# A change to a kernel

A Trainium2 kernel in raw Bass. Each change is traced through the code before it is run; then its result is given, and at the end why.

## The inputs

From the reference program:

~~~python
D_MODEL = 1024
BATCH = 1
SEQ = 1024
DEPTH = 1
DEC_BATCH = 8
DEC_SEQ = 4
PAST_LEN = 2048
PAGE_SIZE = 128
ATT_WIDTH = D_MODEL // 2
CONV_WIDTH = D_MODEL - ATT_WIDTH
DIFF_HEAD_DIM = 64
ATT_V_DIM = 2 * DIFF_HEAD_DIM
N_ATT_HEADS = ATT_WIDTH // ATT_V_DIM
IN_COLS = 3 * ATT_WIDTH + 2 * CONV_WIDTH
CONV_K = 31
N_BUCKETS = 32
MAX_DISTANCE = 128
N_MEM = 256
N_X_HEADS = 4
X_HEAD_DIM = D_MODEL // N_X_HEADS
D_FF = ((8 * D_MODEL + 3 * 256 - 1) // (3 * 256)) * 256
Q_BLOCK = 128
RMS_EPS = 1e-6
LN_EPS = 1e-5
ATT_SCALE = DIFF_HEAD_DIM ** -0.5
X_SCALE = X_HEAD_DIM ** -0.5
kernel_name = "hymba_diffattn_conformer_step"
~~~

The reference program's inputs, by name, type and shape:

~~~text
x_prompt: float32 [1, 1024, 1024]
x_sample: float32 [8, 4, 1024]
mem_prompt: float32 [1, 256, 1024]
cache_k: float32 [1, 160, 128, 4, 128]
cache_v: float32 [1, 160, 128, 4, 128]
state_conv: float32 [1, 8, 30, 512]
cache_mem_k: float32 [1, 8, 256, 4, 256]
cache_mem_v: float32 [1, 8, 256, 4, 256]
page_table: int32 [8, 16]
rel_bias_table: float32 [32, 4]
norm_mix_pre: float32 [1, 1024]
norm_mix_post: float32 [1, 1024]
w_in: float32 [1, 1024, 2560]
lambda_q1: float32 [1, 64]
lambda_k1: float32 [1, 64]
lambda_q2: float32 [1, 64]
lambda_k2: float32 [1, 64]
subln_g: float32 [1, 128]
dw_w: float32 [1, 31, 512]
dw_b: float32 [1, 512]
conv_ln_g: float32 [1, 512]
conv_ln_b: float32 [1, 512]
beta_att: float32 [1, 512]
beta_conv: float32 [1, 512]
w_out: float32 [1, 1024, 1024]
norm_x_pre: float32 [1, 1024]
norm_x_post: float32 [1, 1024]
w_xq: float32 [1, 1024, 1024]
w_xk: float32 [1, 1024, 1024]
w_xv: float32 [1, 1024, 1024]
w_xo: float32 [1, 1024, 1024]
norm_ffn_pre: float32 [1, 1024]
norm_ffn_post: float32 [1, 1024]
w_gate: float32 [1, 1024, 2816]
w_up: float32 [1, 1024, 2816]
w_down: float32 [1, 2816, 1024]
~~~

## The kernel

This version passes the check below. Parts that the changes do not touch are left out, as marked.

~~~python
import math
from contextlib import ExitStack
import numpy as np
import concourse.bass as bass
from concourse import mybir
F32 = mybir.dt.float32
F32R = mybir.dt.float32r
I32 = mybir.dt.int32
ALU = mybir.AluOpType
ACT = mybir.ActivationFunctionType
AX = mybir.AxisListType
ds = bass.ds
P = 128
D = 1024
TP = 1024
DB, DS = 8, 4
TS = DB * DS
T = TP + TS
KT = D // P
CHUNK = T // 3
NH = 4
CT = 4
CK = 31
PAGES = 16
NBUCKET = 32
NMEM = 256
DFF = 2816
QT = TP // P
ROWS = 8
SC = DB * NH * ROWS
SCALE = 64 ** -0.5
XSCALE = 256 ** -0.5
LAM_INIT = 0.8 - 0.6 * math.exp(0.0)
RMS_EPS, LN_EPS = 1e-6, 1e-5
MASKED = -1e30
GROUPS = [8, 8, 6]
PHASES = [("in", 10), ("out", 4), ("mem", 8), ("xq", 4), ("xo", 4),
# ... lines 38 to 44 left out
ALL_TILES = 2 * _n
VROW = {"mix_pre": 0, "mix_post": 8, "x_pre": 16, "x_post": 24, "ffn_pre": 32, "ffn_post": 40,
        "subln": 48, "dw_b": 49, "ln_g": 53, "ln_b": 57, "b_att": 61, "b_conv": 65}
NVEC = 69
# ... lines 49 to 67 left out
def hymba_step(nc, io):
    ctx = ExitStack()
    with ctx:
        def sem(name):
            return ctx.enter_context(nc.semaphore(name))
        base = (nc.sbuf_base + 31) // 32 * 32
        XB = KT * T * 4
        R1, R2A, R2B, R3 = base, base + 2 * XB, base + 3 * XB, base + 4 * XB
        RW = R3 + XB
        RC = RW + 32768
        TB4 = T * 4
        def at(name, shape, dt, off):
            return nc.alloc_sbuf_tensor_at(name, shape, dt, offset=off)
        XH = at("XH", [P, KT, T], F32R, R1)
        XL = at("XL", [P, KT, T], F32R, R1 + XB)
        H = at("H", [P, KT, T], F32, R2A)
        QK = at("QK", [P, KT, T], F32, R2A)
        Y = at("Y", [P, KT, T], F32, R3)
        HH = at("HH", [P, 8, T], F32R, R2A)
        HL = at("HL", [P, 8, T], F32R, R2B)
        RAW = [at(f"RAW{i}", [P, 8, 256], F32, RW + 8192 * i) for i in range(2)]
        WH = [at(f"WH{i}", [P, 8, P], F32R, RW + 16384 + 4096 * i) for i in range(2)]
        WL = [at(f"WL{i}", [P, 8, P], F32R, RW + 24576 + 4096 * i) for i in range(2)]
        IDENT = at("IDENT", [P, P], F32, RC)
        ONES = at("ONES", [P, P], F32, RC + 512)
        VECS = at("VECS", [P, 72], F32, RC + 1024)
        DW = at("DW", [P, 128], F32, RC + 1312)
        SMALL = at("SMALL", [P, 128], F32, RC + 1824)
        BIAST = at("BIAST", [P, NH, 256], F32, RC + 2336)
        TA = at("TA", [P, T], F32, RC + 2336)
        TB = at("TB", [P, T], F32, RC + 2336 + TB4)
        SB15 = at("SB15", [P, NH, 2, DS], F32, RC + 6432)
        NB = at("NB", [TS, DS, NH], F32, RC + 6560)
        KTOK = at("KTOK", [P, QT, P], F32, RC + 6656)
        SNEW = at("SNEW", [TS, SC], F32, RC + 6656)
        B4 = at("B4", [P, 4, NH * ROWS], F32, RC + 6656 + 1024)
        PM = at("PM", [P, SC], F32, RC + 6656 + 2048)
        QBS = at("QBS", [P, NH * (32 + ROWS)], F32, RC + 6656 + 3072)
        SNR = at("SNR", [P, 2, TS], F32, RC + 6656 + 3712)
        VROWS = at("VROWS", [NVEC, P], F32, R1)
        DWROWS = at("DWROWS", [CK * CT, P], F32, R1 + 512)
        LROWS = at("LROWS", [1, 4, 64], F32, R1 + 1024)
        TAB = at("TAB", [NBUCKET + 1, NH], F32, R1 + 2048)
        HOT = at("HOT", [NBUCKET + 1, 1024], F32, R1 + 2304)
        BVEC = at("BVEC", [NH, 384], F32, R1 + 6400)
        STATE = at("STATE", [120, 2, 512], F32, R1 + 8192)
        XIN = [at(f"XIN{i}", [P, D], F32, R3 + 4096 * i) for i in range(4)]
        XSIN = at("XSIN", [TS, D], F32, R3 + 16384)
        GP = at("GP", [P, CT, CK - 1 + TP], F32, R2B)
        GS = at("GS", [P, CT, DB, CK - 1 + DS], F32, R2B + 16864)
        ST = [at(f"ST{i}", [P, T], F32, R2B + 21216 + TB4 * i) for i in range(2)]
        KNEW = at("KNEW", [TS, 512], F32, R2B + 21216 + 2 * TB4)
        VNEW = at("VNEW", [TS, 512], F32, R2B + 21216 + 2 * TB4 + 2048)
        VTOK = at("VTOK", [P, QT, 512], F32, R3)
        CY = at("CY", [P, CT, T], F32, R3 + 16384)
        PT = at("PT", [P, P], I32, R2B + 21216 + 2 * TB4)[64:65, :]
        OTHER = at("OTHER", [TS, DB], F32, RC + 1824 + 352)
        VS = at("VS", [P, NH, TS], F32, R3 + 33280)
        OSB = at("OSB", [P, P], F32, R3 + 33280)
        PG = at("PG", [P, PAGES, 512], F32, R1)
        SD = at("SD", [P, 2, PAGES * P], F32, R1 + 32768)
        CNEW = at("CNEW", [P, CT, TS], F32, R1 + 36864)
        CTOK = at("CTOK", [TS, 2, 512], F32, R1 + 32768)
        KTS = [at(f"KTS{i}", [P, 512], F32, R1 + 49152 + 2048 * i) for i in range(2)]
        VST = [at(f"VST{i}", [P, 8, 32], F32, R1 + 49152 + 1024 * i) for i in range(2)]
        OB = at("OB", [P, 512], F32, R1 + 51200)
        PB = [at("PB0", [P, 2, TP], F32, R1 + 53248), at("PB1", [P, 2, TP], F32, R2B + 21216)]
        WT = at("WT", [P, QT, P], F32, R1 + 61440)
        QZ = at("QZ", [P, 2, P], F32, R1 + 65536)
        QB = at("QB", [P, DB, NH, ROWS], F32, R1 + 66560)
        def norm_scratch(tag, off, off2):
            t = [at(f"{tag}{i}", [P, T], F32, off + TB4 * i) for i in range(4)]
            u = [at(f"{tag}t{i}", [P, T], F32, off2 + TB4 * i) for i in range(2)]
            return t + u
        N0 = [None] + [at(f"N0{i}", [P, T], F32, R3 + 20480 + TB4 * i) for i in range(3)] \
            + [at(f"N0t{i}", [P, T], F32, R2B + 21216 + TB4 * i) for i in range(2)]
        NM = norm_scratch("NM", R2B + 16384, RC + 2336)
        MG = [at(f"MG{i}", [P, T], F32, R2B + 21216 + TB4 * i) for i in range(2)] \
            + [at(f"MGt{i}", [P, T], F32, RC + 2336 + TB4 * i) for i in range(2)]
        SEL = at("SEL", [P, NH, P], F32, R3)
        MRAW = at("MRAW", [P, 2, D], F32, R2B + 8192)
        KMT = at("KMT", [P, KT, NMEM], F32, R2B)
        VM = at("VM", [P, 2, D], F32, R2B + 8192)
        MH = at("MH", [P, KT, NMEM], F32R, R1)
        ML = at("ML", [P, KT, NMEM], F32R, R1 + 8192)
        VMT = at("VMT", [P, KT, NMEM], F32, R1 + 16384)
        KMTOK = at("KMTOK", [P, 2, D], F32, R1 + 24576)
        CKV = [at(f"CKV{i}", [P, 2, D], F32, R1 + 8192 * i) for i in range(2)]
        Q2S = [at(f"Q2S{i}", [P, KT, P], F32, R1 + 16384 + 4096 * i) for i in range(2)]
        XP = [at(f"XP{i}", [P, NH, NMEM], F32, R1 + 24576 + 4096 * i) for i in range(2)]
        XPT = [at(f"XPT{i}", [P, 8, P], F32, R1 + 32768 + 4096 * i) for i in range(2)]
        CKT = [at(f"CKT{i}", [P, 2, NMEM], F32, R1 + 40960 + 2048 * i) for i in range(2)]
        XS = at("XS", [P, NMEM], F32, R1 + 45056)
        OX = at("OX", [P, NMEM], F32, R1 + 46080)
        YZ = at("YZ", [P, KT, DB * (TS + DS)], F32, R1 + 49152)
        PTZ = at("PTZ", [P, 2, NH, DB * (TS + DS)], F32, R1 + 58368)
        HST = [at(f"HST{i}", [P, KT, P], F32, R1 + 4096 * i) for i in range(2)]
        OUTS = [at(f"OUTS{i}", [P, D], F32, R1 + 8192 + 4096 * i) for i in range(2)]
        PS = ctx.enter_context(nc.psum_tensor("PS", [P, 8, 512], F32))
        PSF = PS[:, :, :].rearrange("p b n -> p (b n)")
        hD = nc.dram_tensor("h_spill", (P, KT * T), F32, kind="Internal").ap()
        bD = nc.dram_tensor("bias_rows", (NH, P, 384), F32, kind="Internal").ap()
        EPS, LEPS = SMALL[:, 0:1], SMALL[:, 1:2]
        NLAM = SMALL[:, 2:3]
        LAMW = SMALL[0:1, 4:12]
        GATT = SMALL[:, 12:16]
# ... lines 174 to 177 left out
        RAT = [SMALL[:, 36 + i:37 + i] for i in range(2)]
        DMX, DMXN = SMALL[:, 40:42], SMALL[:, 42:44]
        DNM, DSUM, DSUMN, DRS = (SMALL[:, 80 + 2 * i:82 + 2 * i] for i in range(4))
        XMX = [SMALL[:, 44 + 4 * i:48 + 4 * i] for i in range(2)]
        XNM = [SMALL[:, 52 + 4 * i:56 + 4 * i] for i in range(2)]
        XSUM = [SMALL[:, 60 + 4 * i:64 + 4 * i] for i in range(2)]
        XRS = [SMALL[:, 68 + 4 * i:72 + 4 * i] for i in range(2)]
        XMXS, XNMS, XSUMS, XRSS = (SMALL[:, 76 + i:77 + i] for i in range(4))
        def vec(name, i=0):
            c = VROW[name] + i
            return VECS[:, c:c + 1]
        def bc3(ps_first):
            return PS[:, ps_first:ps_first + 3, 0:CHUNK]
        def slot(h, qb):
            return QT * h + QT - 1 - qb
        def groups(qb):
            return [(0, min(4, qb + 1))] + ([(4, qb + 1)] if qb >= 4 else [])
        def group0(h, qb):
            return 12 * h + (2 * (QT - 1 - qb) if qb >= 4 else 8 + 3 - qb)
        PAGE_BANK = [5, 5, 5, 4, 4, 4, 5, 5]
        def own_columns(ap):
            return ap.rearrange("p c (b w) -> p c b w", w=TS + DS)[:, :, :, 0:DS]
        def tok3(ap):
            return ap.rearrange("p (c n) -> p c n", c=3)
# ... lines 202 to 206 left out
        AHEAD_RAW, AHEAD = 4, 2
# ... lines 208 to 211 left out
        set_pe = sem("set_pe")
        set_v = sem("set_v")
        set_a = sem("set_a")
        bvec_out = sem("bvec_out")
        bias_in = sem("bias_in")
        pt_in = sem("pt_in")
        x_in = [sem(f"x_in{i}") for i in range(4)]
        xs_in = sem("xs_in")
        x_turned = sem("x_turned")
        x_taken_a = sem("x_taken_a")
        x_taken_v = sem("x_taken_v")
        h_spilled = sem("h_spilled")
        h_back = sem("h_back")
        def norm_sems(tag):
            steps = ([] if tag == "mix" else ["y_summed", "y_root", "y_scaled", "h_new", "h_new_v"]) \
                + ([] if tag == "end" else ["squared", "summed", "root"]) + (["scaled"] if tag == "mix" else [])
            return {n: sem(f"{tag}_{n}") for n in steps}
# ... lines 229 to 232 left out
        IN = {"mix": 0, "out": KT, "x": 2 * KT, "xo": 3 * KT, "ffn": 4 * KT}
        OF = {"mix": n_mix, "x": n_x, "ffn": n_ffn}
# ... lines 235 to 286 left out
        YN = {"out": 0, "xo": KT, "d2": 2 * KT}
# ... lines 288 to 321 left out
        SET_BVEC, SET_ALL = 7, 12
        SM_NEG, SM_ALL = 9, 13
        SM_EXP, SM_TURNED = 4, 12
        DEC_ALL = 5
        MGP_VAR, MGP_HEAD, MGP_WIDE = 1, 1 + CT, 1 + CT + NH
        MGA_ROOT, MGA_HEAD, MGA_ROOTH = CT + 1, CT + 1, CT + NH + 2
        MGV_INV, MGV_INVH = CT + 1, 2 * CT + 2
        WIDE_BANK, WIDE_AFTER = (3, 0, 3, 3), (0, 0, 1, 3)
        XSM_ALL = 9
        STORED_MIXER, OUT_STORES = 6, 7
        @block.sync
        def _(sp):
            def pair_in(p, slot, halves, first=False):
                if not first:
                    sp.wait_ge(split_done, 2 * p - 2 + AHEAD_RAW)
                for dst, src in halves:
                    sp.dma_start(dst, src).then_inc(raw_landed[slot], 16)
            def columns(w, slot, col):
                rows = w.rearrange("(k p) n -> p k n", p=P)
                kt = w.shape[0] // P
                return [(RAW[slot][:, a:b, :], rows[:, a:b, ds(col, 256)])
                        for a, b in ((0, kt // 2), (kt // 2, kt))]
            def two(w, slot, col0, w1, col1):
                return [(RAW[slot][:, :, 128 * n:128 * n + 128],
                         x.rearrange("(k p) n -> p k n", p=P)[:, :, ds(c, 128)])
                        for n, (x, c) in enumerate(((w, col0), (w1, col1)))]
            def stream(w, name, col=0):
                with sp.Fori(0, PAIRS[name] // 2) as i:
                    for s in range(2):
                        pair_in(PAIR0[name] + 2 * i + s, s, columns(w, s, col + 512 * i + 256 * s))
            w_in = io["w_in"][0]
            for t in range(4):
                sp.dma_start(XIN[t][:, :], io["x_prompt"][0, P * t:P * t + P, :]).then_inc(x_in[t], 16)
            sp.dma_start(XSIN[:, :], io["x_sample"].rearrange("b t d -> (b t) d")).then_inc(xs_in, 16)
            GA, GG = 3 * 512, 4 * 512
            for p in range(2):
                pair_in(p, p, two(w_in, p, GA + P * p, w_in, GG + P * p), first=True)
            for t in range(4, 8):
                sp.wait_ge(x_turned, t - 3)
                sp.dma_start(XIN[t - 4][:, :], io["x_prompt"][0, P * t:P * t + P, :]).then_inc(x_in[t - 4], 16)
            for p in range(2, 4):
                pair_in(p, p % 2, two(w_in, p % 2, GA + P * p, w_in, GG + P * p))
# ... lines 364 to 372 left out
            def page_in(cache, b, j):
                page = sp.value_load(PT[:, ds(PAGES * b + j, 1)], min_val=0, max_val=n_pages - 1)
                src = cache[0].rearrange("n s h d -> n s (h d)")[ds(page, 1), :, :].rearrange("n s d -> (n s) d")
                sp.dma_start(PG[:, j, :], src).then_inc(pg_in[j], 16)
# ... lines 377 to 412 left out
        def _(pool):
            def store(dst, src, s=outs):
                pool.dma_start(dst, src).then_inc(s, 16)
# ... lines 416 to 422 left out
            pool.memset(LEPS, LN_EPS).then_inc(ones_ok, 1)
            pool.wait_ge(set_v, SET_BVEC)
            pool.dma_start(bD, BVEC[:, :].unsqueeze(1).to_broadcast([NH, P, 384])).then_inc(bvec_out, 16)
            pool.wait_ge(bvec_out, 16)
            pool.dma_start(BIAST[:, :, :], bass.AP(tensor=bD.tensor, offset=127,
                                                   ap=[[383, P], [384 * P, NH], [1, 256]])).then_inc(bias_in, 16)
            pool.wait_ge(x_taken_a, QT + 1)
            pool.wait_ge(x_taken_v, QT)
            pool.dma_start(hD, H[:, :, :].rearrange("p k t -> p (k t)")).then_inc(h_spilled, 16)
            pool.wait_ge(x_turned, QT + 1)
            pool.wait_ge(in_lo, IN["mix"] + KT)
            pool.memset(CY[:, :, :], 0.0).then_inc(ones_ok, 1)
# ... lines 435 to 475 left out
            def residual(norm, first=False):
                if first:
                    pool.wait_ge(h_back, 16)
                for k in range(0, KT, 2):
                    pool.wait_ge(norm["y_scaled"], k + 1)
                    pool.tensor_tensor(H[:, k, :], H[:, k, :], Y[:, k, :], ALU.add).then_inc(norm["h_new"], 1)
# ... lines 482 to 524 left out
        def _(act):
            def copy(dst, src, **kw):
                return act.activation(dst, src, ACT.Copy, **kw)
            def load(dst, src, s=rows_in):
                act.dma_start(dst, src).then_inc(s, 16)
# ... lines 530 to 535 left out
                v = io[name][0].rearrange("(k p) -> k p", p=P)
                load(VROWS[VROW[key]:VROW[key] + v.shape[0], :], v)
            load(DWROWS[:, :], io["dw_w"][0].rearrange("j (c p) -> (j c) p", p=P))
            for n, name in enumerate(("lambda_q1", "lambda_k1", "lambda_q2", "lambda_k2")):
                load(LROWS[:, n, :], io[name])
            load(HOT[:, :], io["hot"][:, 0:1024])
            load(TAB[0:NBUCKET, :], io["rel_bias_table"])
            load(OTHER[:, :], io["other"])
            load(PT, io["page_table"].rearrange("b n -> (b n)").unsqueeze(0), pt_in)
            for a in range(2):
                load(STATE[:, a, :], io["state_conv"][0, 4 * a:4 * a + 4].rearrange("b t c -> (b t) c"), state_in)
            act.wait_ge(set_v, 3)
            act.activation(LAMW[:, 2:4], LAMW[:, 0:2], ACT.Exp).then_inc(set_a, 1)
            with act.Fori(0, 2) as i:
                for j in range(4):
                    act.wait_ge(x_turned, 4 * i + j + 1)
                    copy(H[:, 0:4, ds(512 * i + P * j, P)], PS[:, 2 * j, :].rearrange("p (k t) -> p k t", t=P))\
                        .then_inc(x_taken_a, 1)
            act.wait_ge(x_turned, QT + 1)
            copy(H[:, :, TP:T], PS[:, 0, 0:KT * TS].rearrange("p (k t) -> p k t", t=TS)).then_inc(x_taken_a, 1)
            def root(dst, src, s, width=D, eps=EPS):
                act.activation(dst, src, ACT.Sqrt, scale=1.0 / width, bias=eps).then_inc(s, 1)
            def pre_norm(norm, scratch, joined=True):
                r, sq, pr = scratch[1], scratch[2:4], scratch[4:6]
                for k in range(KT):
                    if joined:
                        act.wait_ge(norm["h_new" if k % 2 == 0 else "h_new_v"], k // 2 + 1)
                    if k >= 2:
                        act.wait_ge(norm["summed"], k - 1)
                    act.activation(sq[k % 2][:, :], H[:, k, :], ACT.Square).then_inc(norm["squared"], 1)
                act.wait_ge(norm["summed"], KT)
                root(tok3(r[:, :]), bc3(3), norm["root"])
                for k in range(KT):
                    act.wait_ge(norm["scaled"], k + 1)
                    copy(XH[:, k, :], pr[k % 2][:, :]).then_inc(in_hi, 1)
            def late_norm(norm, scratch, gain):
                sq = scratch[2:4]
                for k in range(KT):
                    act.wait_ge(norm["h_new" if k % 2 == 0 else "h_new_v"], k // 2 + 1)
                    if k >= 2:
                        act.wait_ge(norm["summed"], k - 1)
                    act.activation(sq[k % 2][:, :], H[:, k, :], ACT.Square).then_inc(norm["squared"], 1)
                    act.activation(XH[:, k, :], H[:, k, :], ACT.Identity, scale=vec(gain, k)).then_inc(in_hi, 1)
                act.wait_ge(norm["summed"], KT)
                root(tok3(TB[:, :]), bc3(3), norm["root"])
            def post_norm(norm, scratch):
                act.wait_ge(norm["y_summed"], 1)
                root(tok3(scratch[0][:, :]), bc3(0), norm["y_root"])
            act.wait_ge(x_taken_v, QT)
            act.wait_ge(x_taken_a, QT + 1)
            act.wait_ge(ones_ok, 4)
            act.wait_ge(set_v, SET_ALL)
            act.wait_ge(bvec_out, 16)
            pre_norm(n_mix, N0, joined=False)
            act.wait_ge(ones_ok, 5)
            for c in range(CT):
                act.activation(CY[:, c, :], CY[:, c, :], ACT.Identity, bias=vec("dw_b", c)).then_inc(cy_ok, 1)
            t0 = TILE0["in"]
            with act.Fori(0, CT) as i:
                act.wait_ge(tile_done, t0 + 2 * i + 1 + AHEAD)
                act.wait_ge(glu_done, 2 * i)
                copy(tok3(ST[0][:, :]), bc3(0)).then_inc(psum_free, 1)
                act.wait_ge(tile_done, t0 + 2 * i + 2 + AHEAD)
                act.activation(tok3(ST[1][:, :]), bc3(3), ACT.Sigmoid).then_inc(psum_free, 1)
# ... lines 600 to 632 left out
            def att_exp(h, qb, m):
                r = qb % 2
                n = P * (qb + 1)
                act.wait_ge(negmax, slot(h, qb) + 1)
                act.activation(PB[r][:, m, 0:n], PSF[:, TP * m:TP * m + n], ACT.Exp, bias=NMX2[r][:, m:m + 1],
                               scale=SCALE, accum_out=SUM2[r][:, m:m + 1]).then_inc(p_done, 1)
            def att_take(h, qb):
                s = slot(h, qb)
                for g, (a, b) in enumerate(groups(qb)):
                    act.wait_ge(w_turned, group0(h, qb) + g + 1)
                    if g == 0:
                        act.wait_ge(pv_done, s)
                    copy(WT[:, a:b, :].rearrange("p a t -> p (a t)"), PS[:, 4, 0:P * (b - a)]).then_inc(wt_ok, 1)
                act.wait_ge(pv_done, s + 1)
                act.wait_ge(rsum, s + 1)
                act.wait_ge(o_turned, s)
                copy(OSB[:, :], PS[:, 5, 0:P], scale=RS2[qb % 2][:, 0:1]).then_inc(o_ok, 1)
            def half_pages(batch, half, a, b):
                for j in range(a, b):
                    act.wait_ge(k_turned, PAGES * batch + 8 * half + j + 1)
                    copy(KTS[j % 2][:, :], PS[:, 6 + j % 2, :]).then_inc(k_taken, 1)
# ... lines 654 to 665 left out
            for src, sums in ((SD, DSUM), (SNR, DSUMN)):
                for g in range(2):
                    act.activation(src[:, g, :], src[:, g, :], ACT.Exp, bias=DNM[:, g:g + 1], scale=SCALE,
                                   accum_out=sums[:, g:g + 1]).then_inc(sm_a, 1)
            for c in range(8):
# ... lines 671 to 705 left out
            def take_y(name):
                t1 = TILE0[name]
                with act.Fori(0, KT // 2) as i:
                    for s in range(2):
                        n = 2 * i + s
                        act.wait_ge(y_added, YN[name] + n)
                        act.wait_ge(tile_done, t1 + n + 1 + AHEAD)
                        act.activation(tok3(TA[:, :]), bc3(3 * s), ACT.Square).then_inc(y_squared, 1)
                        copy(tok3(Y[:, ds(n, 1), :].rearrange("p a t -> p (a t)")), bc3(3 * s)).then_inc(psum_free, 1)
# ... lines 715 to 721 left out
            def mem_tile(i, s, dst):
                act.wait_ge(tile_done, t1 + i + s + 1 + AHEAD)
                copy(dst, PS[:, 3 * s, 0:NMEM]).then_inc(psum_free, 1)
# ... lines 725 to 738 left out
            def stage_query(q):
                copy(Q2S[q % 2][:, :, :], Y[:, :, P * q:P * q + P]).then_inc(q2_ok, 1)
            def cross_pair(i, last):
                for s in range(2):
                    q = 2 * i + s
                    act.wait_ge(x_negmax, q + 1)
                    for h in range(NH):
                        act.activation(XP[s][:, h, :], PSF[:, 1024 * s + NMEM * h:1024 * s + NMEM * (h + 1)], ACT.Exp,
                                       bias=XNM[s][:, h:h + 1], scale=XSCALE, accum_out=XSUM[s][:, h:h + 1])\
                            .then_inc(x_p, 1)
# ... lines 749 to 762 left out
            act.wait_ge(xsm_v, 2)
            act.activation(XS[:, :], PS[:, 0, 0:NMEM], ACT.Exp, bias=XNMS, scale=XSCALE, accum_out=XSUMS)\
                .then_inc(xsm_a, 1)
            for k in range(KT):
# ... lines 767 to 796 left out
        def _(dve):
            def split_at(t_base, i4, v):
                slot = (v // 2) % 2
                t = t_base + 4 * i4 + v
                raw = RAW[slot][:, :, P * (v % 2):P * (v % 2) + P]
                dve.wait_ge(raw_landed[slot], 32 * (t_base // 4 + v // 4 + 1) + 32 * i4)
                dve.wait_ge(tile_done, t + 1)
                dve.tensor_copy(WH[v % 2][:, :, :], raw).then_inc(hi_done, 1)
                dve.wait_ge(hi_done, t + 1)
                dve.tensor_tensor(WL[v % 2][:, :, :], raw, WH[v % 2][:, :, :].bitcast(F32), ALU.subtract)\
                    .then_inc(split_done, 1)
            dve.sem_inc(split_done, AHEAD_RAW)
            dve.wait_ge(rows_in, 16 * 20)
            for n in range(2):
                dve.tensor_tensor_reduce(LROWS[:, 2 * n, :], LROWS[:, 2 * n, :], LROWS[:, 2 * n + 1, :], 1.0, 0.0,
                                         ALU.mult, ALU.add, LAMW[:, n:n + 1]).then_inc(set_v, 1)
            dve.memset(TAB[NBUCKET:NBUCKET + 1, :], 1.0).then_inc(set_v, 1)
            dve.wait_ge(set_a, 1)
            dve.tensor_tensor(LAMW[:, 4:5], LAMW[:, 3:4], LAMW[:, 2:3], ALU.subtract).then_inc(set_v, 1)
            dve.wait_ge(set_v, 4)
            dve.tensor_scalar(LAMW[:, 5:6], LAMW[:, 4:5], -LAM_INIT, None, ALU.add).then_inc(set_v, 1)
            dve.wait_ge(set_pe, 2)
            dve.tensor_copy(VECS[:, 0:NVEC], PS[:, 6, 0:NVEC]).then_inc(set_v, 1)
            dve.wait_ge(set_pe, 3)
            dve.tensor_copy(BVEC[:, :], PS[0:NH, 7, 0:384]).then_inc(set_v, 1)
            dve.wait_ge(set_pe, 2)
            dve.tensor_copy(DW[:, 0:CK * CT], PS[:, 6, P:P + CK * CT]).then_inc(set_v, 1)
            dve.wait_ge(set_v, 8)
            dve.wait_ge(set_pe, 4)
            for j in range(2):
                dve.tensor_copy(SB15[:, :, j, :], PS[:, 5, 0:16].rearrange("p (q h) -> p h q", h=NH))
            dve.tensor_copy(NB[:, :, :], PS[0:TS, 5, 16:32].rearrange("p (q h) -> p q h", h=NH))
            dve.tensor_copy(NLAM, PS[:, 5, 32:33]).then_inc(set_v, 1)
            dve.tensor_scalar(GATT, VECS[:, VROW["b_att"]:VROW["b_att"] + NH], vec("subln"), 1.0 - LAM_INIT,
                              ALU.mult, ALU.mult).then_inc(set_v, 1)
            for a in range(2):
                dve.wait_ge(set_pe, 5 + a)
                dve.tensor_copy(GS[:, :, 4 * a:4 * a + 4, 0:CK - 1],
                                PS[:, 4 - a, 0:480].rearrange("p (c b t) -> p c b t", c=CT, b=4)).then_inc(set_v, 1)
            with dve.Fori(0, 2) as i:
                for j in range(4):
                    dve.wait_ge(x_turned, 4 * i + j + 1)
                    dve.tensor_copy(H[:, 4:8, ds(512 * i + P * j, P)],
                                    PS[:, 2 * j + 1, :].rearrange("p (k t) -> p k t", t=P)).then_inc(x_taken_v, 1)
            def pre_norm(name, scratch, gain):
                norm, first = OF[name], IN[name]
                r, pr = scratch[1], scratch[4:6]
                dve.wait_ge(norm["root"], 1)
                dve.reciprocal(r[:, :], r[:, :]).then_inc(inverse, 1)
                dve.wait_ge(inverse, {"mix": 1, "x": 3, "ffn": 5}[name])
                def low(k):
                    dve.wait_ge(in_hi, first + k + 1)
                    dve.tensor_tensor(XL[:, k, :], pr[k % 2][:, :], XH[:, k, :].bitcast(F32), ALU.subtract)\
                        .then_inc(in_lo, 1)
                for k in range(KT):
                    if k >= 2:
                        dve.wait_ge(in_lo, first + k - 1)
                    dve.scalar_tensor_tensor(out=pr[k % 2][:, :], in0=H[:, k, :], scalar=vec(gain, k), in1=r[:, :],
                                             op0=ALU.mult, op1=ALU.mult).then_inc(norm["scaled"], 1)
                    if k >= 1:
                        low(k - 1)
                low(KT - 1)
            def late_norm(norm, name, gain):
                for k in range(KT):
                    dve.wait_ge(in_hi, IN[name] + k + 1)
                    dve.scalar_tensor_tensor(out=XL[:, k, :], in0=H[:, k, :], scalar=vec(gain, k),
                                             in1=XH[:, k, :].bitcast(F32), op0=ALU.mult, op1=ALU.subtract)\
                        .then_inc(in_lo, 1)
                dve.wait_ge(norm["root"], 1)
                dve.reciprocal(TB[:, :], TB[:, :]).then_inc(inverse, 1)
                dve.wait_ge(inverse, {"x": 3, "ffn": 5}[name])
            def post_norm(norm, scratch, gain, spills=16):
                r = scratch[0]
                dve.wait_ge(norm["y_root"], 1)
                dve.reciprocal(r[:, :], r[:, :]).then_inc(inverse, 1)
                dve.wait_ge(inverse, {"mix_post": 2, "x_post": 4, "ffn_post": 6}[gain])
                for k in range(KT):
                    dve.scalar_tensor_tensor(out=Y[:, k, :], in0=Y[:, k, :], scalar=vec(gain, k), in1=r[:, :],
                                             op0=ALU.mult, op1=ALU.mult).then_inc(norm["y_scaled"], 1)
                    for n in ([k - 1] if k % 2 == 0 and k else [k] if k == KT - 1 else []):
                        dve.wait_ge(norm["y_scaled"], n + 1)
                        dve.wait_ge(h_back, spills)
                        dve.tensor_tensor(H[:, n, :], H[:, n, :], Y[:, n, :], ALU.add).then_inc(norm["h_new_v"], 1)
# ... lines 880 to 894 left out
            def conv(j):
                dve.wait_ge(conv_step, 8 * j)
                for c in range(CT):
                    w = DW[:, ds(CT * j + c, 1)]
                    dve.scalar_tensor_tensor(out=CY[:, c, 0:TP], in0=GP[:, c, ds(j, TP)], scalar=w,
                                             in1=CY[:, c, 0:TP], op0=ALU.mult, op1=ALU.add).then_inc(conv_step, 1)
                    y = CY[:, c, TP:T].rearrange("p (b t) -> p b t", t=DS)
                    dve.scalar_tensor_tensor(out=y, in0=GS[:, c, :, ds(j, DS)], scalar=w, in1=y,
                                             op0=ALU.mult, op1=ALU.add).then_inc(conv_step, 1)
# ... lines 904 to 911 left out
            def att_out(h, qb):
                s = slot(h, qb)
                dve.wait_ge(o_turned, s + 1)
                dve.tensor_copy(QK[:, ds(NH + h, 1), P * qb:P * qb + P].rearrange("p a t -> p (a t)"),
                                PS[:, 4, 0:P]).then_inc(att_ok, 1)
# ... lines 917 to 941 left out
            def stage_batch(b):
                dve.tensor_copy(QBS[:, :].rearrange("p (h w) -> p h w", w=32 + ROWS)[:, :, 0:ROWS],
                                QB[:, ds(b, 1), :, :].rearrange("p a h r -> p (a h) r")).then_inc(qbs_ok, 1)
            def scores_out(i, e):
                rows = slice(32 * (e // 2), 32 * (e // 2) + 32)
                for first, last in ((0, 3), (3, 6), (6, 8)):
                    a = 1024 * (e % 2) + P * first
                    w = P * (last - first)
                    dve.wait_ge(s_done, PAGES * 4 * i + 8 * e + last)
                    dve.tensor_copy(SD[rows, ds(i, 1), a:a + w].rearrange("p g n -> p (g n)"),
                                    PS[rows, PAGE_BANK[first], P:P + w]).then_inc(s_taken, 1)
# ... lines 953 to 1039 left out
            def low_conv(c):
                dve.wait_ge(in_hi, IN["out"] + c + 1)
                dve.scalar_tensor_tensor(out=XL[:, NH + c, :], in0=CY[:, c, :], scalar=vec("b_conv", c),
                                         in1=XH[:, NH + c, :].bitcast(F32), op0=ALU.mult, op1=ALU.subtract)\
                    .then_inc(in_lo, 1)
# ... lines 1045 to 1058 left out
                def tile(i, v, ahead):
                    if ahead:
                        split_at(t1, i, v + 2)
                    n = 4 * i + v
                    if accumulate:
                        dst = Y[:, ds(n, 1), :].rearrange("p a t -> p (a t)") if not isinstance(n, int) else Y[:, n, :]
                        dve.wait_ge(tile_done, t1 + n + 1 + AHEAD)
                        dve.tensor_tensor(tok3(dst), bc3(3 * (v % 2)), tok3(dst), ALU.add).then_inc(psum_free, 1)
                    dve.wait_ge(y_squared, YN[name] + n + 1)
                    dve.wait_ge(y_added, YN[name] + n)
                    dve.tensor_tensor(TB[:, :], TB[:, :], TA[:, :], ALU.add).then_inc(y_added, 1)
# ... lines 1070 to 1095 left out
            def cross_weights(q, s):
                dve.wait_ge(xs_done, q + 1)
                sc = PSF[:, 1024 * s:1024 * s + 1024].rearrange("p (h n) -> p h n", h=NH)
                dve.tensor_reduce(XMX[s], sc, AX.X, ALU.max).then_inc(xq_v, 1)
                dve.wait_ge(xq_v, 2 * q + 1)
                dve.tensor_scalar(XNM[s], XMX[s], -XSCALE, None, ALU.mult).then_inc(x_negmax, 1)
                dve.wait_ge(x_p, NH * q + NH)
                dve.reciprocal(XRS[s], XSUM[s]).then_inc(xq_v, 1)
                dve.wait_ge(xq_v, 2 * q + 2)
                dve.tensor_tensor(XP[s][:, :, :], XP[s][:, :, :], XRS[s].unsqueeze(2).to_broadcast([P, NH, NMEM]),
                                  ALU.mult).then_inc(x_pn, 1)
            def cross_out(q, first_token):
                dve.wait_ge(x_pv, q + 1)
                dve.tensor_copy(Y[:, :, ds(first_token, P)],
                                PS[:, 6:8, :].rearrange("p a (k t) -> p (a k) t", t=P)).then_inc(x_out, 1)
# ... lines 1111 to 1198 left out
        def _(pe):
            pe.sem_inc(tile_done, AHEAD)
            def turn(dst, src):
                k = src.shape[0]
                return pe.transpose(dst, src, IDENT[0:k, 0:k])
            def tile(t, u, xh, xl, kt=KT, chunks=3, width=CHUNK):
                pe.wait_ge(split_done, t + 1 + AHEAD_RAW)
                pe.wait_ge(psum_free, t + 1)
                for c in range(chunks):
                    cols = slice(width * c, width * c + width)
                    out = PS[:, 3 * u + c, 0:width]
                    for k in range(kt):
                        pe.matmul(out, WH[u][:, k, :], xh[:, k, cols], start=(k == 0), stop=False)
                        pe.matmul(out, WH[u][:, k, :], xl[:, k, cols], start=False, stop=False)
                        mm = pe.matmul(out, WL[u][:, k, :], xh[:, k, cols], start=False, stop=(k == kt - 1))
                mm.then_inc(tile_done, 1)
            def first_tile(t, xh, xl, arrives, kt=KT, order=None):
                pe.wait_ge(split_done, t + 1 + AHEAD_RAW)
                pe.wait_ge(psum_free, t + 1)
                for n in range(kt):
                    arrives(n)
                    k = order[n] if order else n
                    for c in range(3):
                        cols = slice(CHUNK * c, CHUNK * c + CHUNK)
                        out = PS[:, c, 0:CHUNK]
                        pe.matmul(out, WH[0][:, k, :], xh[:, k, cols], start=(n == 0), stop=False)
                        pe.matmul(out, WH[0][:, k, :], xl[:, k, cols], start=False, stop=False)
                        mm = pe.matmul(out, WL[0][:, k, :], xh[:, k, cols], start=False, stop=(n == kt - 1))
                mm.then_inc(tile_done, 1)
            def input_of(name):
                def wait(k):
                    pe.wait_ge(in_hi, IN[name] + k + 1)
                    pe.wait_ge(in_lo, IN[name] + k + 1)
                return wait
            def project(name, xh, xl, arrives=None, order=None, **kw):
                first = 0
                if arrives is not None:
                    first_tile(TILE0[name], xh, xl, arrives, order=order, **kw)
                    tile(TILE0[name] + 1, 1, xh, xl, **kw)
                    first = 1
                with pe.Fori(first, PAIRS[name]) as i:
                    for u in range(2):
                        tile(TILE0[name] + 2 * i + u, u, xh, xl, **kw)
            pe.wait_ge(ident_ok, 2)
            pe.wait_ge(ones_ok, 1)
            pe.wait_ge(rows_in, 16 * 20)
            turn(PS[:, 6, 0:NVEC], VROWS[:, :]).then_inc(set_pe, 1)
            turn(PS[:, 6, P:P + CK * CT], DWROWS[:, :]).then_inc(set_pe, 1)
            pe.wait_ge(set_v, 5)
            pe.matmul(PS[0:NH, 7, 0:384], TAB[:, :], HOT[:, 0:384], start=True, stop=True).then_inc(set_pe, 1)
            for q in range(DS):
                pe.matmul(PS[:, 5, NH * q:NH * q + NH], HOT[:, 384 + P * q:512 + P * q], TAB[:, :],
                          start=True, stop=True)
                pe.matmul(PS[0:TS, 5, 16 + NH * q:16 + NH * q + NH], HOT[:, 896 + TS * q:896 + TS * q + TS], TAB[:, :],
                          start=True, stop=True)
            pe.matmul(PS[:, 5, 32:33], ONES[0:1, :], LAMW[:, 5:6], start=True, stop=True).then_inc(set_pe, 1)
            pe.wait_ge(state_in, 32)
            for a in range(2):
                for c in range(CT):
                    x = turn(PS[:, 4 - a, 120 * c:120 * c + 120], STATE[:, a, P * c:P * c + P])
                x.then_inc(set_pe, 1)
            pe.wait_ge(set_v, SET_ALL)
            with pe.Fori(0, 2) as i:
                pe.wait_ge(x_taken_a, 4 * i)
                pe.wait_ge(x_taken_v, 4 * i)
                for j in range(4):
                    pe.wait_ge(x_in[j], 16 * i + 16)
                    for k in range(KT):
                        x = turn(PS[:, 2 * j + k // 4, P * (k % 4):P * (k % 4) + P], XIN[j][:, P * k:P * k + P])
                    x.then_inc(x_turned, 1)
            pe.wait_ge(xs_in, 16)
            pe.wait_ge(x_taken_a, QT)
            for k in range(KT):
                x = turn(PS[:, 0, TS * k:TS * k + TS], XSIN[:, P * k:P * k + P])
            x.then_inc(x_turned, 1)
            def sum_over_channels(first, src, start, stop):
                for c in range(3):
                    mm = pe.matmul(PS[:, first + c, 0:CHUNK], ONES[:, :], src[:, CHUNK * c:CHUNK * c + CHUNK],
                                   start=start, stop=stop)
                return mm
            def pre_norm(norm, scratch):
                pe.wait_ge(x_taken_v, QT)
                for k in range(KT):
                    pe.wait_ge(norm["squared"], k + 1)
                    sum_over_channels(3, scratch[2 + k % 2], k == 0, k == KT - 1).then_inc(norm["summed"], 1)
            pre_norm(n_mix, N0)
            t0 = TILE0["in"]
            first_tile(t0, XH, XL, input_of("mix"))
            tile(t0 + 1, 1, XH, XL)
            with pe.Fori(1, CT) as i:
                for u in range(2):
                    tile(t0 + 2 * i + u, u, XH, XL)
            with pe.Fori(0, NH) as i:
                for u in range(2):
                    tile(t0 + 8 + 2 * i + u, u, XH, XL)
                    pe.wait_ge(kv_staged, 2 * i + u + 1)
                    pe.wait_ge(kv_taken, 2 * i + u)
                    for b in range(QT):
                        x = turn(PS[:, 6 + b // 4, P * (b % 4):P * (b % 4) + P], ST[u][:, P * b:P * b + P])
                    x.then_inc(kv_turned, 1)
            with pe.Fori(0, NH // 2) as i:
# ... lines 1300 to 1302 left out
            for h in range(NH):
                turn(PS[0:TS, 6, P * h:P * h + P], QK[:, h, TP:T])
                x = turn(PS[0:TS, 7, P * h:P * h + P], VS[:, h, :])
            x.then_inc(new_turned, 1)
            pe.wait_ge(new_taken, 2)
            pe.wait_ge(cnew_ok, 1)
            for c in range(CT):
                turn(PS[0:CK - 1, 6, P * c:P * c + P], GP[:, c, TP:TP + CK - 1])
                x = turn(PS[0:TS, 7, P * c:P * c + P], CNEW[:, c, :])
            x.then_inc(conv_turned, 1)
            pe.wait_ge(qb_ok, 2)
# ... lines 1314 to 1318 left out
            def scores(h, qb):
                s = slot(h, qb)
                n = P * (qb + 1)
                pe.wait_ge(qz_ok, 2 * s + 2)
                pe.wait_ge(p_done, 2 * s)
                for m in range(2):
                    for a in range(0, n, 512):
                        w = min(512, n - a)
                        x = pe.matmul(PS[:, 2 * m + a // 512, 0:w], QZ[:, m, :],
                                      QK[:, ds(h, 1), a:a + w].rearrange("p a t -> p (a t)"), start=True, stop=True)
                x.then_inc(qk_done, 1)
            def weigh(h, qb, pages_read=None):
# ... lines 1331 to 1334 left out
                def turn_group(g, a, b):
                    pe.wait_ge(wt_ok, g0 + g)
                    for k in range(a, b):
                        x = turn(PS[:, 4, P * (k - a):P * (k - a) + P], PB[qb % 2][:, 0, P * k:P * k + P])
                    x.then_inc(w_turned, 1)
                def values(g, a, b):
                    pe.wait_ge(wt_ok, g0 + g + 1)
                    for k in range(a, b):
                        x = pe.matmul(PS[:, 5, 0:P], WT[:, k, :], VTOK[:, k, ds(P * h, P)],
                                      start=(k == 0), stop=(k == qb))
                    return x
# ... lines 1346 to 1354 left out
            def turn_out(h, qb):
                pe.wait_ge(o_ok, slot(h, qb) + 1)
                turn(PS[:, 4, 0:P], OSB[:, :]).then_inc(o_turned, 1)
            def page_scores(i, e, j):
                b, half = 4 * i + e // 2, e % 2
# ... lines 1360 to 1373 left out
            def key_pages(i, e):
                b, half = 4 * i + e // 2, e % 2
                for j in range(8):
# ... lines 1377 to 1381 left out
                    for h in range(NH):
                        x = turn(PS[:, 6 + j % 2, P * h:P * h + P], PG[:, r, P * h:P * h + P])
                    x.then_inc(k_turned, 1)
                    if j == 0 and e:
# ... lines 1386 to 1400 left out
            pe.wait_ge(k_taken, DB * PAGES)
            turn(PS[:, 6, 0:P], B4[:, :, :].rearrange("p b c -> p (b c)"))
            for g in range(2):
                x = turn(PS[:, 6, P + TS * g:P + TS * g + TS], SNEW[:, P * g:P * g + P])
            x.then_inc(sm_p, 1)
            pe.wait_ge(p_done, 2 * 2 * QT)
# ... lines 1407 to 1410 left out
            for c in range(8):
                pe.wait_ge(sm_a, max(SM_EXP, SM_EXP + c - 1))
                for k in range(4):
                    a = 512 * (c % 4) + P * k
                    x = turn(PS[:, 6 + c % 2, P * k:P * k + P], SD[:, c // 4, a:a + P])
                x.then_inc(sm_p, 1)
            pe.wait_ge(sm_v, 12)
            for g in range(2):
                x = turn(PS[0:TS, 5, P * g:P * g + P], SNR[:, g, :])
            x.then_inc(sm_p, 1)
            pe.wait_ge(sm_v, SM_ALL)
            def value_pages(h, e):
                b, half = e // 2, e % 2
                pe.wait_ge(v_staged, QT * h + e + 1 - 2 * QT)
                for j in range(8):
                    r = 8 * half + j
                    pe.wait_ge(pg_in[r], 16 * DB + 16 * (4 * h - 8 + b) + 16)
                    pe.matmul(PS[32 * b:32 * b + 32, 7, :], VST[half][:, j, :], PG[:, r, :],
                              start=(r == 0), stop=(r == PAGES - 1)).then_inc(v_used, 1)
            with pe.Fori(2, NH) as h:
# ... lines 1431 to 1441 left out
                for n in range(NH):
                    x = turn(PS[:, 6, P * n:P * n + P], OB[:, P * n:P * n + P])
                x.then_inc(ob_turned, 1)
            pe.wait_ge(ob_out, 2)
# ... lines 1446 to 1469 left out
            def post_norm(norm, name):
                pe.wait_ge(y_added, YN[name] + KT)
                sum_over_channels(0, TB, True, True).then_inc(norm["y_summed"], 1)
            pe.wait_ge(mem_in, 16)
            for k in range(KT):
                if k >= 2:
                    pe.wait_ge(mem_lo, k - 1)
                for a in range(2):
                    x = turn(PS[:, 6 + k % 2, P * a:P * a + P], MRAW[:, a, P * k:P * k + P])
                x.then_inc(mem_turned, 1)
            post_norm(n_x, "out")
# ... lines 1481 to 1483 left out
            for n in range(4):
# ... lines 1485 to 1487 left out
                for k in range(KT):
                    x = turn(PS[:, 6 + k // 4, P * (k % 4):P * (k % 4) + P], src[:, k, P * (n % 2):P * (n % 2) + P])
                x.then_inc(memkv_turned, 1)
            pre_norm(n_x, NM)
# ... lines 1492 to 1495 left out
            def cross_scores(q, s):
                pe.wait_ge(q2_ok, q + 1)
                if not isinstance(q, int) or q >= 2:
                    pe.wait_ge(x_p, NH * (q - 1))
                for h in range(NH):
                    for k in range(2):
                        x = pe.matmul(PSF[:, 1024 * s + NMEM * h:1024 * s + NMEM * h + NMEM], Q2S[s][:, 2 * h + k, :],
                                      KMT[:, 2 * h + k, :], start=(k == 0), stop=(k == 1))
                x.then_inc(xs_done, 1)
            def cross_values(q, s):
                pe.wait_ge(x_pn, q + 1)
                pe.wait_ge(x_ptok, q)
                for h in range(NH):
                    for k in range(2):
                        n = 2 * h + k
                        x = turn(PS[:, 4 + n // 4, P * (n % 4):P * (n % 4) + P], XP[s][:, h, P * k:P * k + P])
                x.then_inc(x_pt, 1)
                pe.wait_ge(x_ptok, q + 1)
# ... lines 1514 to 1531 left out
            def memory_scores(n):
                b, h = divmod(n, NH)
                pe.wait_ge(ck_taken, n + 1)
                for d in range(2):
                    x = pe.matmul(PS[32 * h:32 * h + 32, 0, 0:NMEM], YZ[:, 2 * h + d, TS * b:TS * b + TS],
                                  CKT[n % 2][:, d, :], start=(b == 0 and d == 0), stop=(b == DB - 1 and d == 1))
                return x
            for b in range(DB):
                pe.wait_ge(ck_in[b % 2], 16 * (b // 2) + 16)
                for h in range(NH):
# ... lines 1542 to 1544 left out
                    for d in range(2):
                        for a in range(2):
                            c = 2 * h + d
                            x = turn(PS[:, 4 + n % 2, NMEM * d + P * a:NMEM * d + P * a + P],
                                     CKV[b % 2][:, a, P * c:P * c + P])
                    x.then_inc(ck_turned, 1)
# ... lines 1551 to 1554 left out
            for a in range(2):
                x = turn(PS[:, 1, P * a:P * a + P], XS[:, P * a:P * a + P])
            x.then_inc(xsm_p, 1)
            pe.wait_ge(xsm_v, 6)
# ... lines 1559 to 1567 left out
            for a in range(2):
                x = turn(PS[:, 3, P * a:P * a + P], OX[:, P * a:P * a + P])
            x.then_inc(xsm_p, 1)
            project("xo", XH, XL, input_of("xo"))
# ... lines 1572 to 1575 left out
            def hidden_of(first):
                def wait(k):
                    pe.wait_ge(hid_hi, first + k + 1)
                    pe.wait_ge(hid_lo, first + k + 1)
                return wait
# ... lines 1581 to 1586 left out
            with pe.Fori(0, QT // 2) as i:
                for s in range(2):
                    pe.wait_ge(e_staged, 2 * i + s + 1)
                    pe.wait_ge(e_taken, 2 * i)
                    for k in range(KT):
                        x = turn(PS[:, 4 * s + k // 4, P * (k % 4):P * (k % 4) + P], HST[s][:, k, :])
                    x.then_inc(e_turned, 1)
            for k in range(KT):
                x = turn(PS[0:TS, 6 + k // 4, P * (k % 4):P * (k % 4) + P], H[:, k, TP:T])
            x.then_inc(e_turned, 1)
_INS = ["x_prompt", "x_sample", "mem_prompt", "cache_k", "cache_v", "state_conv", "cache_mem_k", "cache_mem_v",
# ... lines 1598 to 1601 left out
_OUTS = [("y_prompt", (1, TP, D)), ("y_sample", (DB, DS, D)), ("k_prompt", (1, 1, TP, NH, P)),
# ... lines 1603 to 1605 left out
def kernel(**inputs):
# ... lines 1607 to 1611 left out
    for name in _INS + ["hot", "other"]:
        a = {"hot": hot, "other": other}[name] if name in ("hot", "other") else np.ascontiguousarray(inputs[name])
        arrays[f"in_{name}"] = a
        io[name] = nc.dram_tensor(f"in_{name}", a.shape, mybir.dt.from_np(a.dtype), kind="ExternalInput").ap()
    for name, shape in _OUTS:
        io[name] = nc.dram_tensor(f"out_{name}", shape, F32, kind="ExternalOutput").ap()
# ... lines 1618 to 1621 left out
~~~

## The check

Each version is built for the chip and then run in the instruction-level simulator with its race detector on. The run must end, and the outputs must be finite and agree with the reference within bounds. A version can fail by a data race, a semaphore race, a deadlock, NaN or inf, wrong values, a read of memory that it has not written, or a refusal by the build. The simulator fills memory that was never written with NaN and refuses most reads of bytes that still belong to an earlier tile.

## Change 1, to the kernel above

~~~diff
--- before.py
+++ after.py
@@ -544,8 +544,6 @@
             load(PT, io["page_table"].rearrange("b n -> (b n)").unsqueeze(0), pt_in)
             for a in range(2):
                 load(STATE[:, a, :], io["state_conv"][0, 4 * a:4 * a + 4].rearrange("b t c -> (b t) c"), state_in)
-            act.wait_ge(set_v, 3)
-            act.activation(LAMW[:, 2:4], LAMW[:, 0:2], ACT.Exp).then_inc(set_a, 1)
             with act.Fori(0, 2) as i:
                 for j in range(4):
                     act.wait_ge(x_turned, 4 * i + j + 1)
@@ -553,6 +551,8 @@
                         .then_inc(x_taken_a, 1)
             act.wait_ge(x_turned, QT + 1)
             copy(H[:, :, TP:T], PS[:, 0, 0:KT * TS].rearrange("p (k t) -> p k t", t=TS)).then_inc(x_taken_a, 1)
+            act.wait_ge(set_v, 3)
+            act.activation(LAMW[:, 2:4], LAMW[:, 0:2], ACT.Exp).then_inc(set_a, 1)
             def root(dst, src, s, width=D, eps=EPS):
                 act.activation(dst, src, ACT.Sqrt, scale=1.0 / width, bias=eps).then_inc(s, 1)
             def pre_norm(norm, scratch, joined=True):
@@ -565,6 +565,8 @@
                     act.activation(sq[k % 2][:, :], H[:, k, :], ACT.Square).then_inc(norm["squared"], 1)
                 act.wait_ge(norm["summed"], KT)
                 root(tok3(r[:, :]), bc3(3), norm["root"])
+                act.wait_ge(bvec_out, 16)
+                act.wait_ge(set_v, SET_ALL)
                 for k in range(KT):
                     act.wait_ge(norm["scaled"], k + 1)
                     copy(XH[:, k, :], pr[k % 2][:, :]).then_inc(in_hi, 1)
@@ -584,8 +586,6 @@
             act.wait_ge(x_taken_v, QT)
             act.wait_ge(x_taken_a, QT + 1)
             act.wait_ge(ones_ok, 4)
-            act.wait_ge(set_v, SET_ALL)
-            act.wait_ge(bvec_out, 16)
             pre_norm(n_mix, N0, joined=False)
             act.wait_ge(ones_ok, 5)
             for c in range(CT):
@@ -806,6 +806,11 @@
                 dve.tensor_tensor(WL[v % 2][:, :, :], raw, WH[v % 2][:, :, :].bitcast(F32), ALU.subtract)\
                     .then_inc(split_done, 1)
             dve.sem_inc(split_done, AHEAD_RAW)
+            with dve.Fori(0, 2) as i:
+                for j in range(4):
+                    dve.wait_ge(x_turned, 4 * i + j + 1)
+                    dve.tensor_copy(H[:, 4:8, ds(512 * i + P * j, P)],
+                                    PS[:, 2 * j + 1, :].rearrange("p (k t) -> p k t", t=P)).then_inc(x_taken_v, 1)
             dve.wait_ge(rows_in, 16 * 20)
             for n in range(2):
                 dve.tensor_tensor_reduce(LROWS[:, 2 * n, :], LROWS[:, 2 * n, :], LROWS[:, 2 * n + 1, :], 1.0, 0.0,
@@ -833,11 +838,6 @@
                 dve.wait_ge(set_pe, 5 + a)
                 dve.tensor_copy(GS[:, :, 4 * a:4 * a + 4, 0:CK - 1],
                                 PS[:, 4 - a, 0:480].rearrange("p (c b t) -> p c b t", c=CT, b=4)).then_inc(set_v, 1)
-            with dve.Fori(0, 2) as i:
-                for j in range(4):
-                    dve.wait_ge(x_turned, 4 * i + j + 1)
-                    dve.tensor_copy(H[:, 4:8, ds(512 * i + P * j, P)],
-                                    PS[:, 2 * j + 1, :].rearrange("p (k t) -> p k t", t=P)).then_inc(x_taken_v, 1)
             def pre_norm(name, scratch, gain):
                 norm, first = OF[name], IN[name]
                 r, pr = scratch[1], scratch[4:6]
@@ -1240,6 +1240,21 @@
                     for u in range(2):
                         tile(TILE0[name] + 2 * i + u, u, xh, xl, **kw)
             pe.wait_ge(ident_ok, 2)
+            with pe.Fori(0, 2) as i:
+                pe.wait_ge(x_taken_a, 4 * i)
+                pe.wait_ge(x_taken_v, 4 * i)
+                for j in range(4):
+                    pe.wait_ge(x_in[j], 16 * i + 16)
+                    for k in range(KT):
+                        x = turn(PS[:, 2 * j + k // 4, P * (k % 4):P * (k % 4) + P], XIN[j][:, P * k:P * k + P])
+                    x.then_inc(x_turned, 1)
+            pe.wait_ge(xs_in, 16)
+            pe.wait_ge(x_taken_a, QT)
+            for k in range(KT):
+                x = turn(PS[:, 0, TS * k:TS * k + TS], XSIN[:, P * k:P * k + P])
+            x.then_inc(x_turned, 1)
+            pe.wait_ge(x_taken_a, QT + 1)
+            pe.wait_ge(x_taken_v, QT)
             pe.wait_ge(ones_ok, 1)
             pe.wait_ge(rows_in, 16 * 20)
             turn(PS[:, 6, 0:NVEC], VROWS[:, :]).then_inc(set_pe, 1)
@@ -1257,20 +1272,6 @@
                 for c in range(CT):
                     x = turn(PS[:, 4 - a, 120 * c:120 * c + 120], STATE[:, a, P * c:P * c + P])
                 x.then_inc(set_pe, 1)
-            pe.wait_ge(set_v, SET_ALL)
-            with pe.Fori(0, 2) as i:
-                pe.wait_ge(x_taken_a, 4 * i)
-                pe.wait_ge(x_taken_v, 4 * i)
-                for j in range(4):
-                    pe.wait_ge(x_in[j], 16 * i + 16)
-                    for k in range(KT):
-                        x = turn(PS[:, 2 * j + k // 4, P * (k % 4):P * (k % 4) + P], XIN[j][:, P * k:P * k + P])
-                    x.then_inc(x_turned, 1)
-            pe.wait_ge(xs_in, 16)
-            pe.wait_ge(x_taken_a, QT)
-            for k in range(KT):
-                x = turn(PS[:, 0, TS * k:TS * k + TS], XSIN[:, P * k:P * k + P])
-            x.then_inc(x_turned, 1)
             def sum_over_channels(first, src, start, stop):
                 for c in range(3):
                     mm = pe.matmul(PS[:, first + c, 0:CHUNK], ONES[:, :], src[:, CHUNK * c:CHUNK * c + CHUNK],
~~~

### Trace

1. The diff in order.
 - Act: the `Exp` on `LAMW` and its `act.wait_ge(set_v, 3)` move below the nine `H` copies.
 - Act `pre_norm`: `bvec_out` 16 and `set_v` `SET_ALL` are now waited on after `root`, before the `XH` writes. The same two waits leave the place before `pre_norm(n_mix, ...)`.
 - DVE: the eight `H[:, 4:8]` copies (odd PSUM banks, `x_taken_v`) move ahead of the setup.
 - PE: the `XIN`/`XSIN` transposes (banks 0 to 7, `x_turned`) move ahead of the setup, followed by waits on `x_taken_a` QT+1 and `x_taken_v` QT. At the old place `pe.wait_ge(set_v, SET_ALL)` goes away.

2. Can the new order deadlock? PE's x turns need `ident_ok`, `x_in` and the taken counts. Trip 0 waits on 0 and produces `x_turned` 1 to 4; Act and DVE reach 4 each; trip 1 waits on 4 and `x_in[j]` 32. SP refills at `x_turned` 1 to 4. The sample turn waits on `x_taken_a` 8, and Act's ninth copy gives 9 = QT+1. DVE then makes `set_v` 1, 2, 3, Act does its Exp, and DVE gives 4 and 5, which PE's `set_v, 5` needs. Act reaches `pre_norm` only after the Exp. No cycle appears in the printed lines.

3. Do the moved transposes clash in PSUM with the setup? Setup writes banks 6, 7, 5, 4 and 3 after PE has waited on `x_taken_a` 9 and `x_taken_v` 8. All sixteen half-tile copies and the sample copy have completed by then, so this side is closed.

4. Do SBUF regions clash? `XIN` and `XSIN` occupy R3 to R3+20480; `N0` squares start at R3+20480. `VROWS`, `HOT`, `BVEC` and `STATE` lie in R1, below `XH`. `XH` is first written after `bvec_out` 16 and `set_v` 12. The count 12 is 2 (products), memset 3, subtract 4, add 5, `VECS` 6, `BVEC` 7, `DW` 8, `NLAM` 9, `GATT` 10, and the two `GS` copies 11 and 12. The `XH` write is therefore guarded by the moved waits.

5. What did PE's removed `set_v, SET_ALL` protect? It used to stand between the last setup turn and any later PSUM write. Now the setup ends with `turn(PS[:, 4 - a, 120 * c:120 * c + 120], ...)`: a=0 fills bank 4, a=1 fills bank 3, columns 0 to 479, raising `set_pe` to 5 and 6. The next PE instructions are those of `pre_norm(n_mix, N0)`: `x_taken_v` QT, already met, then `norm["squared"]` k+1, then `sum_over_channels(3, ...)`, writing banks 3, 4 and 5, columns 0 to 351, with `start` true at k=0.

6. Does `squared` carry the missing order? Act raises it after `x_taken_v` 8, `x_taken_a` 9 and `ones_ok` 4. Its wait on `SET_ALL` has moved below `root`, which itself needs `summed` 8, so it comes after all 24 matmuls. `ones_ok` is raised by pool; the `LEPS` memset precedes pool's `set_v` wait, and the fifth raise is the `CY` memset that Act awaits separately. The raises before `LEPS` are partly unprinted, but they precede pool's `set_v, SET_BVEC`. Act's earlier `set_v, 3` is far below 12. Nothing here implies 11 or 12.

7. Who reads those banks? DVE, after `set_pe` 5, copies `PS[:, 4, 0:480]` into `GS`; after `set_pe` 6, `PS[:, 3, 0:480]`. It also copies `SB15`, `NB` and `NLAM` from bank 5 after `set_pe` 4. With k=0, PE can issue the sum into bank 3 directly after its own increment to 6, which is just what releases DVE's read of bank 3. The squares for k=0 and k=1 need no `summed` and may be finished long before. PE write and DVE read are unordered on the same 352 columns, same partitions. The Trainium skill says the hardware does not arbitrate TensorE against VectorE on one bank and quadrant; it raises a collision, and colliding reads are wrong.

8. Could a later PE wait stand between them? `rows_in`, `state_in` and `set_v, 5` all come earlier. The bank 5 reads are `set_v` 9 at most, also not awaited. So the overwrite of `GS`'s source and of the bias columns stays possible, and bank 3 is met first by c=0.

9. Remaining place: `root` reads banks 3 to 5 after `summed` 8, and before its `SET_ALL` wait; DVE's setup copies may still be reading those banks too. This is the same gap.

10. Weighing: no hang and no build objection emerges; operands are unchanged. The unordered pair in step 7 exists on every run for the race detector. Wrong `GS` values would be only a consequence. A data race is forecast, in PSUM banks 3 to 5.

Verdict before the run: it fails with a data race (chance of passing: 4 in 100).

### Result

The version failed with a data race.

~~~text
PsumBankConflict: PSUM bank conflict (core 0): DVE READ(PS) and the earlier PE WRITE(PS) both use PSUM bank 5, partitions 0-31, and nothing orders them: the earlier instruction is PE instruction #95 and engine DVE is only synchronized with PE instructions through #84.
Prior Instruction I-7019 :  PE Matmult out=[dt.float32@PS_set+2560:[[4096, 128], [1, 352]]] in=[dt.float32@N01_117_set+704:[[1056, 128], [1, 352]], dt.float32@ONES_63_set:[[128, 128], [1, 128]]] start_tensor_calc=True stop_tensor_calc=False tile_size=(128, 128) tile_position=(0, 0)  update:S[mix_summed]++1
Current Instruction I-3613 : DVE TensorCopy wait:S[set_pe]>=4 out=[dt.float32@SB15_70_set:[[32, 128], [8, 4], [1, 4]]] in=[dt.float32@PS_set+2560:[[4096, 128], [1, 4], [4, 4]]] 
~~~

## Trying a fix

Step 5 found it; steps 6 and 7 show no order. Bank 5 in the message is `sum_over_channels` at c=2, reading N01, against DVE's `SB15` copy, which waits `set_pe` 4 and is synchronized only through PE #84. A repair must hold PE until `set_v` reaches `SET_ALL`, covering banks 3 to 5.

~~~diff
--- before.py
+++ after.py
@@ -1273,4 +1273,5 @@
                     x = turn(PS[:, 4 - a, 120 * c:120 * c + 120], STATE[:, a, P * c:P * c + P])
                 x.then_inc(set_pe, 1)
+            pe.wait_ge(set_v, SET_ALL)
             def sum_over_channels(first, src, start, stop):
                 for c in range(3):
~~~

At `set_v` 12 DVE has finished its reads of `SB15`, `NB`, `NLAM` and both `GS` copies, so no sum can meet them, and `root` follows through `summed`. The wait adds no cycle: DVE needs `set_pe` 6, raised before it, and Act's `Exp`, which follows the nine copies. The x turns stay early. The remaining risk is a hazard in unprinted lines that the first fault hid. Chance of passing: 93 in 100.

The patched version passed the check.

The pass confirms that the added wait leads to no deadlock and that the check finds no second fault; the patched version was not run on a chip. The patch cures the fault: `set_v` 12 comes from the last `GS` copy, DVE's last setup read of these banks. The early x turns stay. It gives up the overlap of the first norm sums with DVE's setup copies. Act's `SET_ALL` wait put back ahead of `pre_norm(n_mix, ...)` would give the same order through `squared`, but it would hold the squares too.

## Why change 1 failed

The rule is the Trainium skill's PSUM page: TensorE writes and VectorE reads of one bank and quadrant need a semaphore between them. Before the change three paths gave that order: PE's `pe.wait_ge(set_v, SET_ALL)` ahead of the x turns, Act's same wait ahead of the squares, and `x_taken_v`, whose DVE copies followed the setup copies on DVE's queue. On a chip an overlap raises `PSUM_COLLISION` and corrupts reads, and a late read would find sums in place of the bias. Harm is possible there; not run.

The trace in hindsight. The forecast was right. Steps 5 to 7 decided it: the removed PE wait, `squared` not implying 12, and DVE reading banks 3 to 5.

Step 8's "bank 3 is met first by c=0" holds for PE's order, but it is not the pair reported, which lies in bank 5. Step 7 worked through bank 3 and listed bank 5 only as a further reader.

Step 9 is right: `root` reads banks 3 to 5 before Act's moved `SET_ALL` wait, and nothing else orders DVE's setup copies before it. The patched version closes this too, through `summed`.

Step 4's count to 12 is right. Step 4's "`N0` squares start at R3+20480" is not: that offset holds `N00`, the output of `root`, and the squares start one buffer higher, at R3+24704; the conclusion is unaffected. Step 6 rested partly on unprinted `ones_ok` raises; the message's missing order agrees with it. The result settles that nothing in the left-out lines supplied the order.

To carry over. When a block moves and the wait at its head is removed, look at what now follows the place it left: here, list the PSUM banks the next PE matmuls write and check that every other engine's pending reads and writes of them are still ordered first, by a wait on PE or through another engine.
